# A change to a kernel

A Trainium2 kernel in raw Bass. Each change is traced through the code before it is run; then its result is given, and at the end why.

## The inputs

From the reference program:

~~~python
D_MODEL = 1024
BATCH = 1
SEQ = 512
DEPTH = 2
N_MIXERS = 2
HEAD_DIM = 64
N_HEADS = D_MODEL // HEAD_DIM
N_KV_HEADS = N_HEADS // 4
GROUP = N_HEADS // N_KV_HEADS
Q_DIM = N_HEADS * HEAD_DIM
KV_DIM = N_KV_HEADS * HEAD_DIM
QKV_DIM = Q_DIM + 2 * KV_DIM
WINDOW = 128
BLOCK = 128
ROT_DIM = HEAD_DIM // 4
ROPE_THETA = 500000.0
CONV_CH = D_MODEL
CONV_WIDTH = 31
D_FF = 2816
FFN_RES_WEIGHT = 0.5
NORM_EPS = 1e-6
LN_EPS = 1e-5
N_ATTN_LAYERS = (DEPTH + 1) // 2
N_CONV_LAYERS = DEPTH // 2
kernel_name = "hybrid_swa_sink_conformer_conv_macaron"
_drawn_inputs = setup_inputs
def setup_inputs(seed: int = 0) -> dict:
    key = jax.random.key(seed)
    ks = jax.random.split(key, 20)
    def nrm(k, shape, scale):
        return jax.random.normal(k, shape, jnp.float32) * scale
    na, nc = N_ATTN_LAYERS, N_CONV_LAYERS
    return {
        "x": nrm(ks[0], (BATCH, SEQ, D_MODEL), 1.0),
        "norm_pre": 1.0 + nrm(ks[1], (DEPTH, 3, D_MODEL), 0.05),
        "norm_post": 1.0 + nrm(ks[2], (DEPTH, 3, D_MODEL), 0.05),
        "w_ffn_in": nrm(ks[3], (DEPTH, 2, D_MODEL, 2 * D_FF), D_MODEL ** -0.5),
        "w_ffn_out": nrm(ks[4], (DEPTH, 2, D_FF, D_MODEL), D_FF ** -0.5),
        "attn_w_qkv": nrm(ks[5], (na, D_MODEL, QKV_DIM), D_MODEL ** -0.5),
        "attn_b_qkv": nrm(ks[6], (na, QKV_DIM), 0.02),
        "attn_w_o": nrm(ks[7], (na, Q_DIM, D_MODEL), Q_DIM ** -0.5),
        "attn_b_o": nrm(ks[8], (na, D_MODEL), 0.02),
        "attn_sinks": nrm(ks[9], (na, N_HEADS), 0.5),
        "conv_w_pw1": nrm(ks[10], (nc, D_MODEL, 2 * CONV_CH), D_MODEL ** -0.5),
        "conv_b_pw1": nrm(ks[11], (nc, 2 * CONV_CH), 0.02),
        "conv_w_dw": nrm(ks[12], (nc, CONV_WIDTH, CONV_CH), CONV_WIDTH ** -0.5),
        "conv_b_dw": nrm(ks[13], (nc, CONV_CH), 0.02),
        "conv_ln_g": 1.0 + nrm(ks[14], (nc, CONV_CH), 0.05),
        "conv_ln_b": nrm(ks[15], (nc, CONV_CH), 0.02),
        "conv_w_pw2": nrm(ks[16], (nc, CONV_CH, D_MODEL), CONV_CH ** -0.5),
        "conv_b_pw2": nrm(ks[17], (nc, D_MODEL), 0.02),
    }
def setup_inputs(seed=0):
    import zlib
    import numpy as np
    out = dict(_drawn_inputs(seed))
    spreads = {}
    factors = {'attn_sinks': 3.917, 'conv_b_pw1': 4.851, 'conv_ln_b': 5.182, 'conv_b_pw2': 3.273}
    for name, (base, spread) in spreads.items():
        noise = np.random.default_rng([zlib.crc32(name.encode()), seed]).standard_normal(out[name].shape)
        drawn = base * np.exp(spread * noise) if base else spread * noise
        out[name] = __import__('jax').numpy.asarray(drawn.astype(out[name].dtype))
    for name, factor in factors.items():
        out[name] = (out[name] * factor).astype(out[name].dtype)
    return out
~~~

## The kernel

This version passes the check below. Parts that the changes do not touch are left out, as marked.

~~~python
from contextlib import ExitStack
import numpy as np
import concourse.bass as bass
from concourse import mybir
F32 = mybir.dt.float32
F32R = mybir.dt.float32r
BF16 = mybir.dt.bfloat16
ALU = mybir.AluOpType
ACT = mybir.ActivationFunctionType
AX = mybir.AxisListType
P = 128
D = 1024
T = 512
KD = D // P
# ... lines 15 to 17 left out
HEADS, KV, HD = 16, 4, 64
GROUP = HEADS // KV
ROT, THETA = HD // 4, 500000.0
NB = T // P
CW = 31
RING = 4
# ... lines 24 to 26 left out
PH = 4
NT = T // PH
GC = P // PH
GROUPS = P // GC
HALF = P // 2
PAIRS = GROUPS // 2
# ... lines 33 to 41 stand in the diff
QKV_SLOTS, DOWN_SLOTS, PW1_SLOTS = 12, KD, 2 * KD
FFN0 = 0
QKV = FFN0 + FFN_SLOTS
WO = QKV + QKV_SLOTS
FFN1 = WO + DOWN_SLOTS
FFN2 = FFN1 + FFN_SLOTS
PW1 = FFN2 + FFN_SLOTS
PW2 = PW1 + PW1_SLOTS
# ... lines 50 to 61 left out
def build_program(nc, stream, xT, cols_in, rope_c, rope_s, ident_in, ident_b_in, mask_in, mats_in, conv_in,
                  u_dram, z_dram, outT):
    ctx = ExitStack()
    with ctx:
        def sb(name, shape, dt=F32):
            return ctx.enter_context(nc.sbuf_tensor(name, shape, dt))
        def sem(name):
            return ctx.enter_context(nc.semaphore(name))
        h = sb("h_resid", [P, KD, T])
        x_hi, x_lo = sb("x_hi", [P, KD, T], F32R), sb("x_lo", [P, KD, T], F32R)
        a_hi, a_lo = sb("a_hi", [P, BLK, T], F32R), sb("a_lo", [P, BLK, T], F32R)
        f = sb("f_out", [P, KD, T])
        raw = sb("w_raw", [P, RING, SLOT])
        w_hi, w_lo = sb("w_hi", [P, RING, SLOT], F32R), sb("w_lo", [P, RING, SLOT], F32R)
        side_hi, side_lo = sb("w_side_hi", [P, 2, SLOT], F32R), sb("w_side_lo", [P, 2, SLOT], F32R)
        G, U = sb("gate_tmp", [P, 2, T]), sb("up_tmp", [P, 2, T])
        ss = sb("sum_sq", [P, T])
        sq = sb("sq_tmp", [P, 2, T])
        r_pre = sb("r_pre", [P, T])
        cols = sb("cols", [P, N_COLS])
        rc, rs = sb("rope_cos", [P, T]), sb("rope_sin", [P, T])
        ident = sb("ident", [P, P])
        ident_b, mask = sb("ident_b", [P, P], BF16), sb("mask", [P, 2, 2 * P], BF16)
        ones = sb("ones", [P, 1])
        eps, tiny = sb("eps", [P, 2]), sb("tiny", [P, 2])
        qT = sb("qT", [P, KD, T])
        kT = sb("kT", [P, 2, T])
        V = sb("V", [P, NB, KV * HD])
        r_col, root_col = sb("r_col", [P, NB]), sb("root_col", [P, NB])
        mx, m_row, neg_m = sb("mx", [P, 2, 4]), sb("m_row", [P, 4]), sb("neg_m", [P, 2, 4])
        sink_in, sink_e = sb("sink_in", [P, 2, 4]), sb("sink_e", [P, 2, 4])
        row_sum, den = sb("row_sum", [P, 2, 4]), sb("den", [P, 2, 4])
        fv = f[:, :, :].rearrange("p a n -> p (a n)")
        prob = [fv[:, i * 1024:(i + 1) * 1024].rearrange("p (j k) -> p j k", j=4) for i in range(2)]
        probT = [fv[:, 2048 + i * 1024:2048 + (i + 1) * 1024].rearrange("p (kb c) -> p kb c", kb=2)
                 for i in range(2)]
        Vf = V[:, :, :].rearrange("p a n -> p (a n)")
        u = [Vf[:, i * T:(i + 1) * T] for i in range(2)]
        al = a_lo[:, :, :].bitcast(F32).rearrange("p a n -> p (a n)")
        ug = al[:, 0:2 * GROUPS * (PAD + NT)].rearrange("p (i g n) -> p i g n", i=2, g=GROUPS)
        conv_c = sb("conv_consts", [P, P + CONVS * GROUPS + NAT * (CW + 1) + P + PH - 1])
        same_q, b_dw = conv_c[:, 0:P], conv_c[:, P:P + CONVS * GROUPS]
        at = P + CONVS * GROUPS
        w_nat = [[conv_c[:, at + c * CW + i:at + c * CW + i + 1] for i in range(CW)] for c in range(NAT)]
        at += NAT * CW
        b_nat = [conv_c[:, at + c:at + c + 1] for c in range(NAT)]
        at += NAT
        phase = [conv_c[:, at + PH - 1 - q:at + PH - 1 - q + P] for q in range(PH)]
        extra = sb("tap_matrix", [P, SHIFTS * P])
# ... lines 111 to 137 stand in the diff
        WO_BANKS = 4, 5
        A_LAST, B_LAST, BCAST_LAST = (6, 7, 0), (1, 2, 3), bank[0]
        OUT_BANKS = 6, 7, 1, 2
        PE_OUT, PE_FULL = len(OUT_BANKS), 2
        gains = [G[:, :, :].rearrange("p a n -> p (a n)")[:, k * P:(k + 1) * P] for k in range(PE_OUT)]
        last_sq = sq[:, 1, :], sq[:, 0, :], U[:, 0, :]
# ... lines 144 to 160 left out
        s_evac = sem("slot_evacuated")
# ... lines 162 to 166 left out
        s_stat, s_root, s_diag = sem("sum_sq_done"), sem("root_done"), sem("rms_inverted")
        s_bc, s_rpre = sem("rms_broadcast"), sem("r_pre_ready")
# ... lines 169 to 176 left out
        s_sig, s_u = sem("gate_sigmoid"), sem("u_ready")
        s_mats = [sem(f"tap_matrix_loaded{i}") for i in range(MATS)]
        s_ud = [sem(f"u_in_dram{i}") for i in range(2)]
        s_ug = [sem(f"u_groups_loaded{i}") for i in range(2)]
        s_zd = [sem(f"z_in_dram{i}") for i in range(4)]
        s_y = [sem(f"y_loaded{j}") for j in range(KD)]
        s_bm = sem("bias_less_mean")
# ... lines 184 to 190 stand in the diff
        s_dl, s_var = sem("rest_mean_ready"), sem("var_ready")
        s_lroot, s_linv, s_lbc = sem("std_ready"), sem("std_inverted"), sem("mean_and_std_broadcast")
        s_z, s_zact, s_zhi, s_zlo = sem("z_normalised"), sem("z_activated"), sem("z_hi_ready"), sem("z_lo_ready")
        s_out = sem("out_stored")
        s_gain, s_fn = sem("gains_ready"), sem("f_normalised")
        s_sum, s_final = sem("residual_summed"), sem("output_ready")
        HALVES = slice(0, T // 2), slice(T // 2, T)
# ... lines 198 to 203 left out
        def _(sp):
# ... lines 205 to 223 left out
            def by_groups(dram, j):
                return dram[j, :, :].rearrange("(g c) (q n) -> (c q) g n", g=GROUPS, q=PH)
            def load_matrices(i):
                for k in range(MATS + PAIRS * (i - 1) if i else 0, min(MATS + PAIRS * i, PAIRS * CONVS)):
                    if i:
                        sp.wait_ge(s_cv, k - MATS + 1)
                    sp.dma_start(mats[k % MATS], mats_in[k // PAIRS, k % PAIRS, :, :]).then_inc(s_mats[k % MATS], 16)
            def store_u(i):
                sp.wait_ge(s_u, NAT + i + 1)
                sp.dma_start(u_dram[i, :, :], u[i % 2]).then_inc(s_ud[i % 2], 16)
            def load_groups(i):
                sp.wait_ge(s_ud[i % 2], 16 * (i // 2 + 1))
                if i >= 2:
                    sp.wait_ge(s_cv, PAIRS * (i - 1))
                sp.dma_start(ug[:, i % 2, :, PAD:], by_groups(u_dram, i)).then_inc(s_ug[i % 2], 16)
            def store_z(i):
                sp.wait_ge(s_zc, i + 1)
                sp.dma_start(by_groups(z_dram, i), zg[i]).then_inc(s_zd[i % 4], 16)
            def load_y(i):
                sp.wait_ge(s_zd[i % 4], 16 * (i // 4 + 1))
                sp.dma_start(y[:, NAT + i, :], z_dram[i, :, :]).then_inc(s_y[NAT + i], 16)
            conv_turn = (PW1 + 2 * RING) // RING
            loads(2, conv_turn)
            for j in range(KD):
                n = PW1 + 2 * RING + 2 * j
                load(n, n % RING)
                if j >= RING:
                    load_matrices(j - RING + 1)
                load(n + 1, (n + 1) % RING)
                if j == 0:
                    sp.wait_ge(s_root, 3 * 4 + 1)
                    load_matrices(0)
# ... lines 256 to 272 stand in the diff
                sp.dma_start(outT[m * P:(m + 1) * P, tok], h[:, m, tok]).then_inc(s_out, 16)
            for m in range(PE_FULL, KD):
                store(s_ha, PE_FULL, m, HALVES[0])
            for m in range(PE_OUT, KD):
                store(s_h, PE_OUT, m, HALVES[1])
            sp.wait_ge(s_out, 16 * (KD - PE_FULL + KD - PE_OUT + PE_OUT))
        @block.gpsimd
        def _(pool):
            pool.wait_ge(s_h0[KD - 1], 16)
            for dst, src in ((ident_b, ident_b_in), (ident, ident_in), (rc, rope_c), (rs, rope_s)):
                pool.dma_start(dst[:, :], src[:, :]).then_inc(s_const, 16)
# ... lines 284 to 300 left out
            for c in range(NAT):
# ... lines 302 to 304 left out
        def _(pe):
            def mm3(out, lw, lx, first, last):
                nc.tensor.matmul(out, lw[0], lx[0], start=first, stop=False)
# ... lines 308 to 315 left out
            def add_columns(src, first, last, blocks=range(NB)):
                for t in blocks:
                    ins = nc.tensor.matmul(STAT[:, t:t + 1], src[:, t * P:(t + 1) * P], ones[:, 0:1],
                                           start=(first and t == blocks[0]), stop=last, skip_group_check=True)
                return ins
            def broadcast(out=BCAST, blocks=range(NB)):
                for t in blocks:
                    ins = nc.tensor.matmul(out[:, t * P:(t + 1) * P], r_col[:, t:t + 1].broadcast_to([P, P]),
# ... lines 324 to 351 left out
            def four_slots(n0, x, out, hi_ready, lo_ready):
                for k in range(KD - 2):
                    pe.wait_ge(*hi_ready(k))
                    for s in range(RING):
                        if k == 0:
                            pe.wait_ge(s_lo, n0 + s + 1)
                            pe.wait_ge(s_evac, n0 + s - RING + 1)
# ... lines 359 to 369 left out
            def first_four(n0, sub):
# ... lines 371 to 373 left out
                def upper(k, tok):
                    for s in range(RING):
                        if k == 0 and tok == A:
                            pe.wait_ge(s_lo, n0 + s + 1)
                            if s == 0:
                                pe.wait_ge(s_evac0, 2 * sub)
                                pe.wait_ge(s_evac, n0 - RING)
# ... lines 381 to 387 left out
                for k in range(KD):
# ... lines 389 to 392 left out
                    if k == 4:
                        pe.wait_ge(s_diag, 3 * sub)
                        pe.wait_ge(s_evac, n0)
# ... lines 396 to 409 left out
            def first_body(n0, sub):
# ... lines 411 to 414 left out
                for s in range(2):
# ... lines 416 to 419 left out
                    for k in range(KD):
                        if (s, k) == (0, 3):
                            if sub:
                                pe.wait_ge(s_root, 3 * sub)
# ... lines 424 to 432 left out
            def body(n, s):
                pe.wait_ge(s_lo, n + 1)
                pe.wait_ge(s_evac, n + (1 - RING))
                for k in range(KD):
                    last = x_block(s, k)
                last.then_inc(s_mm, 1)
# ... lines 439 to 444 left out
            def down_slot(n, s, blocks=KD, ready=None):
                pe.wait_ge(s_lo, n + 1)
                pe.wait_ge(s_evac, n + (1 - RING))
                for k in range(blocks):
                    if ready:
                        pe.wait_ge(*ready(k))
# ... lines 451 to 453 left out
            def last_slot(n, s, blocks=KD):
                pe.wait_ge(s_lo, n + 1)
                pe.wait_ge(s_evac, n + (1 - RING))
# ... lines 457 to 461 left out
            def post_columns(sub, half):
                blocks = range(half * NB // 2, (half + 1) * NB // 2)
                pe.wait_ge(s_root, 3 * sub + 1 + half)
# ... lines 465 to 467 left out
                add_columns(sq[:, 1, :], False, True, blocks).then_inc(s_stat, 1)
            def last_two(n0, sub, blocks=KD):
# ... lines 470 to 476 left out
                pe.wait_ge(s_evac, n0 + 6)
                for i in range(2):
                    s = 2 + i
                    for k in range(blocks):
# ... lines 481 to 486 left out
                        if (i, k) == (1, 0):
                            pe.wait_ge(s_diag, 3 * sub + 2)
                            pe.wait_ge(s_rpre, sub + 1)
                            broadcast(BCAST, range(NB // 2)).then_inc(s_bc, 1)
# ... lines 491 to 503 left out
            def last_three(n0, blocks):
                A, B = HALVES
                sub = SUBS - 1
                for i in range(3):
                    s = 1 + i
                    pe.wait_ge(s_lo, n0 + 6 + i)
                    if i == 2:
                        pe.wait_ge(s_evac, n0 + 5)
# ... lines 512 to 515 left out
                for i in range(3):
                    s = 1 + i
                    for k in range(blocks):
                        last = mm3(bank[B_LAST[i]][:, B], (blk(w_hi, s, k), blk(w_lo, s, k)),
                                   (a_hi[:, k, B], a_lo[:, k, B]), k == 0, k == blocks - 1)
                        if (i, k) == (0, 4):
                            pe.wait_ge(s_root, 3 * sub + 1)
# ... lines 523 to 526 left out
                        if (i, k) == (1, 1):
                            pe.wait_ge(s_diag, 3 * sub + 2)
                            pe.wait_ge(s_rpre, sub + 1)
                            broadcast(BCAST, range(NB // 2)).then_inc(s_bc, 1)
                    last.then_inc(s_mm, 1)
            def output():
# ... lines 533 to 544 left out
                pe.wait_ge(s_root, 3 * sub + 2)
# ... lines 546 to 559 left out
                pe.wait_ge(s_evac, SLOTS)
# ... lines 561 to 577 left out
            def qkv(n0, sub):
# ... lines 579 to 582 left out
                for half in range(2):
                    n, s = n0 + 10 + half, 2 + half
                    pe.wait_ge(s_lo, n + 1)
                    for t in range(NB):
                        if half == 0 and t % 2 == 0:
                            pe.wait_ge(s_evac, n0 + 7 + t // 2)
# ... lines 589 to 600 left out
            def scores(t):
# ... lines 602 to 604 left out
                if t == 0:
                    pe.wait_ge(s_rpre, 2)
                if t == 1:
                    pe.wait_ge(s_evac, QKV + 10)
# ... lines 609 to 621 left out
            def attention():
# ... lines 623 to 631 left out
                def values(t):
# ... lines 633 to 635 left out
                    if t == 0:
                        pe.wait_ge(s_v, 2)
                        pe.wait_ge(s_evac, QKV + QKV_SLOTS)
# ... lines 639 to 676 left out
                for m in range(2, KD - 2):
                    down_slot(WO + m, m % RING)
                last_two(WO, 1)
            def convolution(n0, sub):
                def convolve(j, halves=range(PAIRS)):
                    if 0 in halves:
# ... lines 683 to 694 stand in the diff
                        for m in range(SHIFTS):
                            for odd, rows, out in ((0, 0, 0), (0, 1, 1), (1, 0, 1), (1, 1, 0)):
                                at, to = slice(rows * HALF, (rows + 1) * HALF), slice(out * HALF, (out + 1) * HALF)
                                block = odd * SHIFTS + m
                                last = nc.tensor.matmul(conv_out[j][to, odd, i * NT:(i + 1) * NT],
                                                        mats[k % MATS][at, block * HALF:(block + 1) * HALF],
                                                        ug[at, j % 2, 2 * i + odd, m:m + NT],
                                                        start=(m == 0), stop=(m == PAD), skip_group_check=True)
                        last.then_inc(s_cv, 1)
                def sum_groups(out, src, first, last):
                    for g in range(GROUPS):
                        ins = nc.tensor.matmul(out[:, 0:NT], same_q, src[:, g, :], start=(first and g == 0),
# ... lines 707 to 756 stand in the diff
                                           v[:, :], start=True, stop=True)
                return ins
            def layer_norm():
                pe.wait_ge(s_dl, 1)
                spread_phases(bank[6], dl).then_inc(s_lbc, 1)
# ... lines 762 to 780 left out
        def _(act):
# ... lines 782 to 793 left out
            def root_of(stat_count, at=slice(0, NB)):
# ... lines 795 to 797 left out
                nc.scalar.activation(root_col[:, at], STAT[:, at], ACT.Sqrt, bias=eps[:, 0:1], scale=1.0 / D
                                     ).then_inc(s_root, 1)
            def keep_r_pre(sub):
                act.wait_ge(s_bc, 3 * sub + 1)
                nc.scalar.activation(r_pre[:, :], BCAST[:, :], ACT.Copy).then_inc(s_rpre, 1)
            def sqrt_table():
                nc.scalar.activation(tiny[:, 0:1], eps[:, 0:1], ACT.Sqrt)
            def pair_steps(n, s, turn, q, chunk, first=False, second=True):
                if not first:
                    next_slot(n, s, turn)
                act.wait_ge(s_evac, n + 1)
# ... lines 809 to 811 left out
                nc.scalar.activation(a_hi[:, chunk, :], U[:, (s // 2) % 2, :], ACT.Copy).then_inc(s_ahi, 1)
                if second:
                    next_slot(n + 1, s + 1, turn)
            def down(n0, last_of=None):
# ... lines 816 to 822 left out
                for m in range(KD - 3 if final else KD - 2):
# ... lines 824 to 828 left out
                    act.wait_ge(s_evac, n + 1)
                    nc.scalar.activation(ss[:, :] if m == 0 else sq[:, m % 2, :], f[:, m, :], ACT.Square
                                         ).then_inc(s_fsq, 1)
                if final:
                    for k in range(PE_OUT):
                        ins = nc.scalar.activation(gains[k], ident[:, :], ACT.Copy, scale=col("post", sub * KD + k))
                    ins.then_inc(s_gain, 1)
# ... lines 836 to 842 left out
                for i in range(2):
# ... lines 844 to 846 left out
                    nc.scalar.activation(sq[:, i, HALVES[0]], f[:, 6 + i, HALVES[0]], ACT.Square).then_inc(s_fsq, 1)
            def last_boundary():
# ... lines 849 to 857 left out
                for i in range(3):
                    act.wait_ge(s_evac, SLOTS - 2 + i)
# ... lines 860 to 871 left out
            def boundary(sub, n0):
                root_of(3 * sub + 2, slice(0, NB // 2))
                for k in range(KD):
                    act.wait_ge(s_ha, KD * sub + k + 1)
                    x_part(sub + 1, k, HALVES[0], s_xa)
                    if k == 1:
                        for i in range(2):
                            act.wait_ge(s_evac, n0 - 1 + i)
# ... lines 880 to 911 left out
            def qkv(n0):
                for c in range(QKV_SLOTS):
# ... lines 914 to 916 left out
                    if 1 <= c <= 10:
                        act.wait_ge(s_evac, n)
                        dst = kT[:, c - 1, :] if c <= 2 else qT[:, c - 3, :]
                        nc.scalar.activation(dst, G[:, (c - 1) % 2, :], ACT.Identity, bias=col("b_qk", c - 1)
# ... lines 921 to 926 left out
            def exps(t):
# ... lines 928 to 930 left out
                for b in range(2):
                    for cc in range(2):
                        j = 2 * b + cc
                        nc.scalar.activation(prob[t % 2][:, j, 2 * P - keys(t // 4):],
                                             scored(bank[(4, 0)[t % 2] + b], t // 4)[:, cc, :], ACT.Exp,
                                             bias=neg_m[:, t % 2, j:j + 1], scale=HD ** -0.5,
# ... lines 937 to 957 left out
                    copy_blocks(t)
                out_hi(steps - 1)
            def conv(n0):
                def square(j):
                    act.wait_ge(s_zc, j + 1)
# ... lines 963 to 973 stand in the diff
                sqrt_table()
# ... lines 975 to 981 stand in the diff
                nc.scalar.activation(tiny[:, 1:2], eps[:, 0:1], ACT.Silu)
                for m in range(KD):
                    act.wait_ge(s_z, m + 1)
                    nc.scalar.activation(f[:, m, :].rearrange("p (n q) -> p q n", q=PH),
                                         y[:, m, :].rearrange("p (q n) -> p q n", q=PH), ACT.Silu,
                                         bias=col("ln_b", m), scale=col("ln_g", m)).then_inc(s_zact, 1)
# ... lines 988 to 992 left out
            for k in range(KD):
                at = slice(k * P, (k + 1) * P)
                act.wait_ge(s_h0[k], 16)
                x_part(0, k, slice(0, T), s_xhi)
# ... lines 997 to 1020 left out
        def _(dve):
            chain = [0]
            def link(ins):
                chain[0] += 1
                ins.then_inc(s_dve, 1)
# ... lines 1026 to 1034 left out
            def invert(count, at=slice(0, NB)):
                dve.wait_ge(s_root, count)
# ... lines 1037 to 1044 left out
            def add_h_square(sub, k):
# ... lines 1046 to 1048 left out
                nc.vector.tensor_tensor(f[:, 0, :], f[:, 0, :], f[:, k, :], ALU.add).then_inc(s_hacc, 1)
            def scale_to(dst, out, n, rpre=None):
                dve.wait_ge(s_mm, n + 1)
                if rpre:
                    dve.wait_ge(s_rpre, rpre)
                nc.vector.tensor_tensor(dst, out[:, :], r_pre[:, :], ALU.mult).then_inc(s_evac, 1)
            def pair_steps(n, s, q, chunk, rpre, out, first=False, second=True):
# ... lines 1056 to 1060 left out
                dve.wait_ge(s_evac, n + 2)
                dve.wait_ge(s_act, q + 1)
                nc.vector.tensor_tensor(U[:, p, :], U[:, p, :], G[:, p, :], ALU.mult).then_inc(s_prod, 1)
# ... lines 1064 to 1074 left out
            def evacuate(n, s, m, how):
                dve.wait_ge(s_mm, n + 1)
                to_f(s, m, how).then_inc(s_evac, 1)
            def add_f_square(sub, m):
# ... lines 1079 to 1081 left out
                nc.vector.tensor_tensor(ss[:, :], ss[:, :], sq[:, m % 2, :], ALU.add).then_inc(s_facc, 1)
# ... lines 1083 to 1087 left out
            def down(n0, how, last_of=None):
# ... lines 1089 to 1103 left out
                if final:
                    add_f_square(sub, 4)
                    for i in range(3):
                        dve.wait_ge(s_mm0, 2 * sub + 1 + i)
                        to_f(A_LAST[i], 5 + i, how, HALVES[0]).then_inc(s_evac0, 1)
                        if i:
                            dve.wait_ge(s_fsq, 10 * sub + 5 + i)
                            dve.wait_ge(s_facc, 7 * sub + 3 + i)
                            nc.vector.tensor_tensor(ss[:, HALVES[0]], ss[:, HALVES[0]], last_sq[i - 1][:, HALVES[0]],
                                                    ALU.add).then_inc(s_facc, 1)
# ... lines 1114 to 1122 left out
            def scale_by_rms(k, tok, out):
                nc.vector.tensor_tensor(f[:, k, tok], f[:, k, tok], out[:, tok], ALU.mult).then_inc(s_dve, 1)
                chain[0] += 1
            def add_residual(sub, k, tok, done):
                dve.wait_ge(s_dve, chain[0])
                nc.vector.scalar_tensor_tensor(out=h[:, k, tok], in0=f[:, k, tok], scalar=col("post", sub * KD + k),
                                               in1=h[:, k, tok], op0=ALU.mult, op1=ALU.add).then_inc(done, 1)
            def last_boundary():
                sub = SUBS - 1
                def for_tensor_engine(k, tok, out):
                    nc.vector.tensor_tensor(f[:, k, tok], f[:, k, tok], out[:, tok], ALU.mult).then_inc(s_fn, 1)
                def last_evacuated(i):
                    dve.wait_ge(s_mm, SLOTS - 2 + i)
                    to_f(B_LAST[i], 5 + i, "add", HALVES[1]).then_inc(s_evac, 1)
# ... lines 1137 to 1157 left out
            def boundary(sub, n0, how):
# ... lines 1159 to 1161 left out
                for k in range(KD):
                    scale_by_rms(k, A, BCAST)
                    add_residual(sub, k, A, s_ha)
                    if k == 1:
                        for i in range(2):
                            dve.wait_ge(s_mm, n0 - 1 + i)
                            to_f(B_BANKS[i], 6 + i, how, B).then_inc(s_evac, 1)
# ... lines 1169 to 1203 left out
            def qkv(n0):
                dve.wait_ge(s_const, CONSTS)
                def rotate(c):
# ... lines 1207 to 1210 left out
                    nc.vector.tensor_tensor(x, U[:, 0, :], U[:, 1, :], ALU.add).then_inc(s_rope, 1)
# ... lines 1212 to 1229 left out
                for t in range(NB):
                    nc.vector.scalar_tensor_tensor(out=V[:, t, :], in0=v_out(t),
                                                   scalar=r_col[:, t:t + 1],
                                                   in1=cols[:, COLS["b_v"]:COLS["b_v"] + 2 * P],
                                                   op0=ALU.mult, op1=ALU.add).then_inc(s_evac if t % 2 else s_v, 1)
            def maxima(t):
# ... lines 1236 to 1241 left out
                for b in range(2):
                    ins = nc.vector.reduce_max(mx[:, i, 2 * b:2 * b + 2],
                                               scored(bank[(4, 0)[i] + b], n),
                                               axis=AX.X)
                link(ins)
                link(nc.vector.scalar_tensor_tensor(out=m_row[:, :], in0=mx[:, i, :], scalar=HD ** -0.5,
                                                    in1=sinks, op0=ALU.mult, op1=ALU.max))
                nc.vector.tensor_scalar(neg_m[:, i, :], m_row[:, :], -1.0, None, ALU.mult)
                nc.vector.tensor_tensor(sink_in[:, i, :], sinks, m_row[:, :], ALU.subtract).then_inc(s_m, 1)
            def normalise(t):
                i = t % 2
                dve.wait_ge(s_exp, t + 1)
                link(nc.vector.tensor_tensor(den[:, i, :], row_sum[:, i, :], sink_e[:, i, :], ALU.add))
                link(nc.vector.reciprocal(den[:, i, :], den[:, i, :]))
                for j in range(4):
                    at = slice(2 * P - keys(t // 4), 2 * P)
                    ins = nc.vector.tensor_scalar(prob[i][:, j, at], prob[i][:, j, at], den[:, i, j:j + 1], None,
                                                  ALU.mult)
                ins.then_inc(s_p, 1)
# ... lines 1261 to 1278 left out
            def conv(n0):
                def gate(j):
                    dve.wait_ge(s_sig, j + 1)
                    if j < NAT:
                        nc.vector.scalar_tensor_tensor(out=u_nat[j][:, CW - 1:], in0=U[:, j % 2, :],
# ... lines 1284 to 1292 stand in the diff
                                                   op0=ALU.add, op1=ALU.mult).then_inc(s_u, 1)
                def by_pairs(z):
                    return z.rearrange("p (i odd) n -> p odd i n", odd=2)
                def convolved(j):
                    return conv_out[j][:, :, 0:PAIRS * NT].rearrange("p odd (i n) -> p odd i n", i=PAIRS)
                def bias_less_mean(j):
                    nc.vector.tensor_tensor(zg[j],
                                            b_dw[:, GROUPS * j:GROUPS * (j + 1), None].broadcast_to([P, GROUPS, NT]),
# ... lines 1301 to 1313 stand in the diff
                                            ALU.subtract).then_inc(s_zc, 1)
                def add_squares(j):
                    dve.wait_ge(s_zsq, j + 1)
                    if j >= 2:
                        dve.wait_ge(s_zsqadd, j - 1)
                    nc.vector.tensor_tensor(zsq_sum, zsq_sum, zsq[j % 2], ALU.add).then_inc(s_zsqadd, 1)
                def taps(k0, count):
                    for k in range(k0, k0 + count):
                        i, c = divmod(k, NAT)
                        if k == 0:
                            dve.wait_ge(s_u, NAT)
                            dve.wait_ge(s_zeros, 4 + NAT)
                        if i == 0:
                            ins = nc.vector.tensor_scalar(nat_acc[c], u_nat[c][:, 0:T], w_nat[c][0], b_nat[c],
                                                          ALU.mult, ALU.add)
                        else:
                            dve.wait_ge(s_tap, k - NAT + 1)
                            ins = nc.vector.scalar_tensor_tensor(out=nat_acc[c], in0=u_nat[c][:, i:i + T],
                                                                 scalar=w_nat[c][i], in1=nat_acc[c],
                                                                 op0=ALU.mult, op1=ALU.add)
                        ins.then_inc(s_tap, 1)
                    return k0 + count
                def direct_centred(c):
                    dve.wait_ge(s_tap, NAT * CW)
                    dve.wait_ge(s_m0bc, 1)
                    nc.vector.tensor_tensor(y[:, c, :].rearrange("p (q n) -> p q n", q=PH),
# ... lines 1340 to 1345 stand in the diff
                        n = n0 + 2 * j + e
# ... lines 1347 to 1390 stand in the diff
                dve.wait_ge(s_sqmm, 1)
                link(nc.vector.scalar_tensor_tensor(out=var[:, :], in0=STAT[:, 0:NT], scalar=1.0 / D, in1=dl_sq[:, :],
                                                    op0=ALU.mult, op1=ALU.subtract))
                nc.vector.tensor_scalar(var[:, :], var[:, :], 0.0, None, ALU.max).then_inc(s_var, 1)
                dve.wait_ge(s_lroot, 1)
                nc.vector.reciprocal(std[:, :], std[:, :]).then_inc(s_linv, 1)
                for m in range(KD):
                    if m >= NAT:
# ... lines 1399 to 1404 left out
                    nc.vector.tensor_tensor(y[:, m, :], y[:, m, :], bank[7][:, :], ALU.mult).then_inc(s_z, 1)
# ... lines 1406 to 1415 left out
            nc.vector.memset(U[:, 0, :], 0.0).then_inc(s_warm, 1)
# ... lines 1417 to 1432 left out
            for sub in HALF_WEIGHT:
                at = cols[:, COLS["post"] + sub * KD:COLS["post"] + (sub + 1) * KD]
                ins = nc.vector.tensor_scalar(at, at, 0.5, None, ALU.mult)
            ins.then_inc(s_half, 1)
# ... lines 1437 to 1468 left out
def tables():
# ... lines 1470 to 1472 left out
    rc, rs = np.ones((P, T), np.float32), np.zeros((P, T), np.float32)
# ... lines 1474 to 1481 left out
    return rc, rs, np.eye(P, dtype=np.float32), mask
# ... lines 1483 to 1502 left out
def kernel(x, norm_pre, norm_post, w_ffn_in, w_ffn_out, attn_w_qkv, attn_b_qkv, attn_w_o, attn_b_o, attn_sinks,
# ... lines 1504 to 1529 left out
    rc, rs, ident, mask = tables()
# ... lines 1531 to 1535 left out
    ins = {"stream": stream, "xT": np.ascontiguousarray(x[0].T), "cols_in": np.ascontiguousarray(col_in),
# ... lines 1537 to 1546 left out
~~~

## The check

Each version is built for the chip and then run in the instruction-level simulator with its race detector on. The run must end, and the outputs must be finite and agree with the reference within bounds. A version can fail by a data race, a semaphore race, a deadlock, NaN or inf, wrong values, a read of memory that it has not written, or a refusal by the build. The simulator fills memory that was never written with NaN and refuses most reads of bytes that still belong to an earlier tile. The race detector takes semaphore waits and drains, with what follows from them, as order. Queue order serves between TensorE's matmuls and transposes, except in the row-tile case below; on another engine it does not order a compute instruction's write after an earlier compute instruction's read, whatever the distance. It also counts as data races, when nothing orders them, two engines on one PSUM bank and 32-partition quadrant, reads included; two matmuls from different row tiles of one tiling mode into one bank and quadrant; and two Pool instructions in which different Q7 cores both read or both write the same 16 partitions, the cores being counted from each operand's start partition. A wait on an engine's compute instruction covers its earlier compute instructions. Most reads of SBUF or PSUM bytes last written under another tensor's name are refused, padding included.

## Change 1, to the kernel above

~~~diff
--- before.py
+++ after.py
@@ -33,9 +33,9 @@
 SHIFTS = (CW - 2 + PH) // PH + 1
 PAD = SHIFTS - 1
 TAPS = SHIFTS * PH
-NAT = 2
+NAT = 1
 CONVS = KD - NAT
-EARLY = 4
+EARLY = 3
 SUBS = 6
 HALF_WEIGHT = (0, 2, 3, 5)
 FFN_SLOTS = 2 * KF + KD * len(FFN_GROUPS)
@@ -111,27 +111,28 @@
         spare = extra[:, 0:2 * T]
         swapped = [*(a_lo[:, k, :].bitcast(F32) for k in range(KD)), spare[:, 0:T], spare[:, T:2 * T]]
         MAT = 2 * SHIFTS * HALF
-        extra2 = sb("tap_matrix2", [P, MAT])
-        mats = [*(fv[:, i * MAT:(i + 1) * MAT] for i in range(3)), extra[:, :], extra2[:, :]]
+        last_z = sb("z_last", [P, T])
+        mats = [*(fv[:, i * MAT:(i + 1) * MAT] for i in range(3)), extra[:, :]]
         MATS = len(mats)
         kf = kT[:, :, :].rearrange("p a n -> p (a n)")
         zg = [z.rearrange("p (g n) -> p g n", g=GROUPS) for z in
-              (kf[:, 0:T], kf[:, T:2 * T], rc[:, :], rs[:, :], U[:, 1, :], G[:, 1, :])]
+              (kf[:, 0:T], kf[:, T:2 * T], rc[:, :], rs[:, :], U[:, 1, :], G[:, 1, :], last_z[:, :])]
         zsq_sum, *zsq = [z.rearrange("p (g n) -> p g n", g=GROUPS) for z in (G[:, 0, :], U[:, 0, :], ss[:, :])]
         m0, dl, var = sb("mean_early", [P, NT]), sb("mean_rest", [P, NT]), sb("var", [P, NT])
         dl_sq, std = m0, var
-        early = sq[:, 0, :].rearrange("p (j n) -> p j n", j=EARLY)
+        early = sq[:, 0, :].rearrange("p (j n) -> p j n", n=NT)
+        rest = sq[:, 1, :].rearrange("p (g n) -> p g n", g=GROUPS)
         y = qT
         yv = y[:, :, :].rearrange("p a n -> p (a n)")
         u_nat = [yv[:, NAT * T + c * (CW - 1 + T):NAT * T + (c + 1) * (CW - 1 + T)] for c in range(NAT)]
         nat_acc = [y[:, KD - NAT + c, :] for c in range(NAT)]
-        nat_sq, nat_sum = nat_acc, sq[:, 1, :]
+        nat_sq = nat_acc
         first_raw = qT[:, :, :].rearrange("p a n -> p (a n)").rearrange("p (s n) -> p s n", s=RING)
         warm = U[:, 0, :].bitcast(BF16)
         two_banks = [ctx.enter_context(nc.psum_tensor(f"bank{i}{i + 1}", [P, 2, T], F32)) for i in range(0, 8, 2)]
         pair = two_banks[3]
         bank = [two_banks[i // 2][:, i % 2, :] for i in range(8)]
-        conv_out = [two_banks[i] for i in (3, 2, 3, 2, 3, 0)]
+        conv_out = [two_banks[i] for i in (3, 3, 3, 3, 3, 0, 1)]
         STAT, BCAST, BCAST_B = bank[4], bank[5], bank[0]
         FIRST_BANKS = 6, 7, 2, 3
         A_BANKS, B_BANKS = (6, 7), (0, 1)
@@ -184,7 +185,7 @@
         s_cv, s_zg = sem("group_convolved"), sem("z_groups_ready")
         s_early = sem("early_groups_added")
         s_tap, s_m0bc, s_nat = sem("tap_added"), sem("early_mean_broadcast"), sem("direct_chunk_centred")
-        s_nsq, s_nsum = sem("direct_chunk_squared"), sem("direct_chunks_added")
+        s_nsq, s_rest = sem("direct_chunk_squared"), sem("rest_added")
         s_m0mm, s_m0, s_zc = sem("early_mean_summed"), sem("early_mean_ready"), sem("z_centred")
         s_zsq, s_sqmm, s_dlmm = sem("z_squared"), sem("z_sq_summed"), sem("rest_summed")
         s_zsqadd = sem("z_sq_added")
@@ -256,17 +257,18 @@
                 if j >= NAT:
                     store_u(j - NAT)
                     load_groups(j - NAT)
-            load_matrices(CONVS - 1)
+            load_matrices(KD - RING + 1)
             for i in range(EARLY):
                 store_z(i)
             sp.wait_ge(s_nat, NAT)
             for i in range(EARLY):
                 load_y(i)
-            store_z(4)
+            for i in range(EARLY, CONVS - 1):
+                store_z(i)
+                load_y(i)
+            store_z(CONVS - 1)
             sp.wait_ge(s_sqmm, 1)
-            load_y(4)
-            store_z(5)
-            load_y(5)
+            load_y(CONVS - 1)
             loads(conv_turn + PW1_SLOTS // RING, SLOTS // RING)
             def store(done, first, m, tok):
                 sp.wait_ge(done, (SUBS - 1) * KD + m - first + 1)
@@ -683,12 +685,10 @@
                         pe.wait_ge(s_ug[j % 2], 16 * (j // 2 + 1))
                         if j == 0:
                             pe.wait_ge(s_zeros, 4)
-                        if j == 1:
-                            pe.wait_ge(s_rpre, sub + 1)
-                        if j >= 2:
-                            pe.wait_ge(s_zg, j - 1)
-                        if j == CONVS - 1:
-                            pe.wait_ge(s_evac, n0 + 14)
+                        if j <= EARLY + 1:
+                            pe.wait_ge(s_zg, j) if j else pe.wait_ge(s_evac, n0 + 2)
+                        else:
+                            pe.wait_ge(s_evac, n0 + PW1_SLOTS - (2 if j < CONVS - 1 else 0))
                     for i in halves:
                         k = PAIRS * j + i
                         pe.wait_ge(s_mats[k % MATS], 16 * (k // MATS + 1))
@@ -707,50 +707,40 @@
                                                stop=(last and g == GROUPS - 1))
                     return ins
                 def sum_early():
-                    pe.wait_ge(s_zg, EARLY)
+                    pe.wait_ge(s_rpre, sub + 1)
                     for j in range(EARLY):
                         pe.wait_ge(s_early, j + 1)
                         last = nc.tensor.matmul(BCAST[:, 0:NT], same_q, early[:, j, :], start=(j == 0),
                                                 stop=(j == EARLY - 1))
                     last.then_inc(s_m0mm, 1)
-                def sum_rest(j):
-                    pe.wait_ge(s_zc, j + 1)
-                    sum_groups(BCAST, zg[j], False, j == CONVS - 1).then_inc(s_dlmm, 1)
-                def sum_direct(out, src, ready, first):
-                    pe.wait_ge(s_nsum, ready)
+                def sum_direct(out, src):
                     for q in range(PH):
                         ins = nc.tensor.matmul(out[:, 0:NT], phase[q], src[:, q * NT:(q + 1) * NT],
-                                               start=(first and q == 0), stop=False)
+                                               start=(q == 0), stop=False)
                     return ins
-                def sum_squares(added):
-                    if added:
-                        pe.wait_ge(s_root, 3 * sub + 1)
-                        sum_direct(STAT, nat_sq[0], 2, True)
-                        pe.wait_ge(s_zsqadd, CONVS - 2)
-                        sum_groups(STAT, zsq_sum, False, False)
-                        return
-                    pe.wait_ge(s_zsq, CONVS)
-                    sum_groups(STAT, zsq[(CONVS - 1) % 2], False, True).then_inc(s_sqmm, 1)
                 first_body(n0, sub)
-                body(n0 + 6, 2)
-                for i in range(EARLY):
-                    for n in range(2 * i + 7, 2 * i + 9):
+                for i in range(EARLY + 1):
+                    for n in range(2 * i + 6, 2 * i + 8):
                         body(n0 + n, n % RING)
+                    if i == EARLY:
+                        sum_early()
                     convolve(i)
-                body(n0 + 15, 3)
-                sum_early()
-                convolve(4, range(0, 1))
+                body(n0 + 14, 2)
                 pe.wait_ge(s_m0, 1)
                 spread_phases(BCAST, m0).then_inc(s_m0bc, 1)
-                convolve(4, range(1, 2))
-                convolve(5, range(0, 1))
+                body(n0 + 15, 3)
+                convolve(4)
                 pe.wait_ge(s_nat, NAT)
-                sum_direct(BCAST, nat_sum, 1, True).then_inc(s_dlmm, 1)
-                sum_rest(4)
-                convolve(5, range(1, 2))
-                sum_squares(True)
-                sum_rest(5)
-                sum_squares(False)
+                sum_direct(BCAST, y[:, 0, :]).then_inc(s_dlmm, 1)
+                convolve(5)
+                pe.wait_ge(s_root, 3 * sub + 1)
+                pe.wait_ge(s_nsq, NAT)
+                sum_direct(STAT, nat_sq[0])
+                convolve(6)
+                pe.wait_ge(s_rest, CONVS - EARLY - 1)
+                sum_groups(BCAST, rest, False, True).then_inc(s_dlmm, 1)
+                pe.wait_ge(s_zsqadd, CONVS - 1)
+                sum_groups(STAT, zsq_sum, False, True).then_inc(s_sqmm, 1)
             def spread_phases(out, v):
                 for q in range(PH):
                     ins = nc.tensor.matmul(out[:, q * NT:(q + 1) * NT], ident[:, q:q + 1].broadcast_to([P, P]),
@@ -963,11 +953,21 @@
                     if j >= 3:
                         act.wait_ge(s_zsqadd, j - 2)
                     nc.scalar.activation(zsq[j % 2] if j else zsq_sum, zg[j], ACT.Square).then_inc(s_zsq, 1)
+                def biased(j):
+                    act.wait_ge(s_cv, PAIRS * (j + 1))
+                    if j > EARLY:
+                        act.wait_ge(s_u, KD)
+                    for g in range(GROUPS):
+                        ins = nc.scalar.activation(zg[j][:, g, :], conv_out[j][:, g % 2, g // 2 * NT:(g // 2 + 1) * NT],
+                                                   ACT.Identity, bias=b_dw[:, GROUPS * j + g:GROUPS * j + g + 1])
+                    ins.then_inc(s_zg, 1)
                 for j in range(KD):
                     for e in range(2):
                         n = n0 + 2 * j + e
                         if n >= n0 + RING - 1:
                             next_slot(n, n % RING, n // RING)
+                        if e == 0 and j >= RING:
+                            biased(j - RING)
                     act.wait_ge(s_evac, n + 1)
                     g = G[:, j % 2, :]
                     nc.scalar.activation(g, g, ACT.Sigmoid, bias=col("b_pw1", KD + j)).then_inc(s_sig, 1)
@@ -975,7 +975,11 @@
                 for c in range(NAT):
                     act.wait_ge(s_nat, c + 1)
                     nc.scalar.activation(nat_sq[c], y[:, c, :], ACT.Square).then_inc(s_nsq, 1)
-                for i in range(CONVS):
+                biased(4)
+                for i in range(EARLY):
+                    square(i)
+                biased(5)
+                for i in range(EARLY, CONVS):
                     square(i)
                 act.wait_ge(s_var, 1)
                 nc.scalar.activation(std[:, :], var[:, :], ACT.Sqrt, bias=eps[:, 1:2]).then_inc(s_lroot, 1)
@@ -1284,9 +1288,10 @@
                                                        scalar=col("b_pw1", j), in1=G[:, j % 2, :],
                                                        op0=ALU.add, op1=ALU.mult).then_inc(s_u, 1)
                         return
-                    if j >= NAT + 2:
-                        dve.wait_ge(s_ud[j % 2], 16 * ((j - NAT) // 2))
-                    nc.vector.scalar_tensor_tensor(out=u[j % 2].rearrange("p (q n) -> p n q", q=PH),
+                    i = j - NAT
+                    if i >= 2:
+                        dve.wait_ge(s_ud[i % 2], 16 * (i // 2))
+                    nc.vector.scalar_tensor_tensor(out=u[i % 2].rearrange("p (q n) -> p n q", q=PH),
                                                    in0=U[:, j % 2, :].rearrange("p (n q) -> p n q", q=PH),
                                                    scalar=col("b_pw1", j),
                                                    in1=G[:, j % 2, :].rearrange("p (n q) -> p n q", q=PH),
@@ -1301,13 +1306,9 @@
                                             m0[:, None, :].broadcast_to([P, GROUPS, NT]), ALU.subtract
                                             ).then_inc(s_bm, 1)
                 def centred(j):
-                    dve.wait_ge(s_bm, j - EARLY + 1)
+                    dve.wait_ge(s_bm, 1)
                     dve.wait_ge(s_cv, PAIRS * (j + 1))
                     nc.vector.tensor_tensor(by_pairs(zg[j]), convolved(j), by_pairs(zg[j]), ALU.add).then_inc(s_zc, 1)
-                def biased(j):
-                    dve.wait_ge(s_cv, PAIRS * (j + 1))
-                    bias = b_dw[:, GROUPS * j:GROUPS * (j + 1), None].broadcast_to([P, GROUPS, NT])
-                    nc.vector.tensor_tensor(by_pairs(zg[j]), convolved(j), by_pairs(bias), ALU.add).then_inc(s_zg, 1)
                 def centre(j):
                     dve.wait_ge(s_zg, j + 1)
                     nc.vector.tensor_tensor(zg[j], zg[j], m0[:, None, :].broadcast_to([P, GROUPS, NT]),
@@ -1340,6 +1341,12 @@
                                             nat_acc[c].rearrange("p (n q) -> p q n", q=PH),
                                             BCAST.rearrange("p (q n) -> p q n", q=PH), ALU.subtract
                                             ).then_inc(s_nat, 1)
+                def add_rest(j):
+                    dve.wait_ge(s_zc, j + 1)
+                    if j > EARLY + 1:
+                        dve.wait_ge(s_rest, j - EARLY - 1)
+                    nc.vector.tensor_tensor(rest, rest if j > EARLY + 1 else zg[EARLY], zg[j], ALU.add
+                                            ).then_inc(s_rest, 1)
                 k = 0
                 for j in range(KD):
                     for e in range(2):
@@ -1347,44 +1354,39 @@
                         if n >= n0 + RING - 1:
                             next_slot(n, n % RING)
                         scale_to((U, G)[e][:, j % 2, :], bank[FIRST_BANKS[n - n0] if n < n0 + RING else n % RING], n, 5)
-                        if (j, e) == (KD - 1, 0):
-                            k = taps(k, 6)
-                            biased(3)
-                        elif e == 0 and j >= RING:
-                            k = taps(k, 11)
-                            biased(j - RING)
-                        elif e == 0 and j == RING - 1:
+                        if e == 0 and RING <= j < RING + EARLY:
                             k = taps(k, 4)
-                        if e == 0 and j >= RING:
                             dve.wait_ge(s_zg, j - RING + 1)
                             nc.vector.reduce_sum(early[:, j - RING, :], zg[j - RING].rearrange("p g n -> p n g"),
                                                  axis=AX.X).then_inc(s_early, 1)
+                        if (j, e) == (KD - 1, 0):
+                            for i in range(EARLY):
+                                centre(i)
+                            direct_centred(0)
                     gate(j)
                     if 2 <= j < KD - 1:
-                        k = taps(k, 3 if j == 2 else 4)
+                        k = taps(k, (3, 5, 4, 4, 3)[j - 2])
+                    if j == KD - 2:
+                        dve.wait_ge(s_m0mm, 1)
+                        nc.vector.tensor_scalar(m0[:, :], BCAST[:, 0:NT], 1.0 / (EARLY * P), None, ALU.mult
+                                                ).then_inc(s_m0, 1)
+                        dve.wait_ge(s_m0, 1)
                 assert k == NAT * CW
-                dve.wait_ge(s_m0mm, 1)
-                nc.vector.tensor_scalar(m0[:, :], BCAST[:, 0:NT], 1.0 / (EARLY * P), None, ALU.mult
-                                        ).then_inc(s_m0, 1)
-                dve.wait_ge(s_m0, 1)
-                for c in range(NAT):
-                    centre(c)
-                for c in range(NAT):
-                    direct_centred(c)
-                for i in range(NAT, EARLY):
-                    centre(i)
-                dve.wait_ge(s_nat, NAT)
-                nc.vector.tensor_tensor(nat_sum, y[:, 0, :], y[:, 1, :], ALU.add).then_inc(s_nsum, 1)
-                bias_less_mean(4)
-                dve.wait_ge(s_nsq, NAT)
-                nc.vector.tensor_tensor(nat_sq[0], nat_sq[0], nat_sq[1], ALU.add).then_inc(s_nsum, 1)
-                centred(4)
+                centre(3)
+                bias_less_mean(6)
                 for i in range(1, EARLY):
                     add_squares(i)
-                bias_less_mean(5)
+                centre(4)
+                add_rest(4)
+                add_squares(3)
+                centre(5)
+                add_rest(5)
                 add_squares(4)
-                centred(5)
-                dve.wait_ge(s_dlmm, 1 + CONVS - EARLY)
+                add_squares(5)
+                centred(6)
+                add_rest(6)
+                add_squares(6)
+                dve.wait_ge(s_dlmm, 2)
                 nc.vector.tensor_scalar(dl[:, :], BCAST[:, 0:NT], 1.0 / D, None, ALU.mult).then_inc(s_dl, 1)
                 dve.wait_ge(s_dl, 1)
                 link(nc.vector.tensor_tensor(dl_sq[:, :], dl[:, :], dl[:, :], ALU.mult))
~~~

### Trace

1. Hunks in order.
- Constants: `NAT` 2→1, so `CONVS` = 7; `EARLY` 4→3.
- Buffers: `extra2` goes, `MATS` = 4; new `last_z` is `zg[6]`; new `rest` = `sq[:, 1, :]`; `conv_out` = pairs (3,3,3,3,3,0,1), that is banks 6/7 five times, then 0/1, then 2/3.
- Semaphores: `s_nsum` replaced by `s_rest`.
- SP: `load_matrices(5)`; new order of `store_z`/`load_y` for 3..6.
- PE `convolve`: new waits on `s_zg`, `s_evac`.
- PE: `sum_early` waits `s_rpre`; new order of bodies, convolutions and sums into `BCAST`, `STAT`.
- ACT: new `biased(j)`, PSUM to `zg[j]`, increments `s_zg`; tail reordered.
- DVE `gate`: index `i = j - NAT`; `centred` waits `s_bm` 1; `biased` removed; `add_rest`; new loop and tail.

2. Constants. `SHIFTS` = 33//4+1 = 9, `NT` = 128, `GROUPS` = 4, `PAIRS` = 2, `MAT` = 1152. Three matrices take 3456 of the 4096 columns of `fv`. SBUF shrinks by 4608 − 2048 bytes. Taps: 3+5+4+4+3 = 19, plus 4 at j = 4, 5, 6 = 12; 31 = `NAT * CW`, the assert holds.

3. Matrices. `load_matrices(0)` loads k 0..3; call i loads k = 2i+2, 2i+3, waiting `s_cv` ≥ k−3. In-loop calls 1..4 at j = 4..7 give k 4..11; call 5 gives 12, 13 = all 14. Can SP block PE? At j = 4, SP issues `load(PW1+16)`, waits `s_cv` 1, 2: `convolve(0)`, which follows bodies 6, 7 and needs `load_groups(0)` from j = 1. At j = 7 it waits `s_cv` 7, 8: `convolve(3)`, needing `load_groups(3)` from j = 4 and k 6, 7 from j = 5. Call 5 waits 9, 10: `convolve(4)`, with k 8, 9 from j = 6. `load_groups(6)` at j = 7 waits `s_cv` 10, same source. Each need is issued earlier; `load` itself is left out.

4. PSUM pair 6/7. `convolve(0)` waits `s_evac` n0+2, the DVE evacuations of `FIRST_BANKS` 6, 7. `convolve(j)`, j = 1..4, waits `s_zg` j, ACT's last read in `biased(j-1)`, and a wait covers the earlier three. `convolve(5)` on banks 0/1 waits n0+14: slots 12, 13 used banks 0, 1. `convolve(6)` on 2/3 waits n0+16. Closed. `spread_phases(bank[6], dl)` waits `s_dl`, after DVE `centre(4)` with `s_zg` 5.

5. Cycles ACT/PE/DVE. `biased(0)` at ACT j = 4 waits `s_cv` 2; bodies 6, 7 need `next_slot` 2, 3, issued by j = 1. `next_slot(n0+9)` follows `biased(0)` and body 9 follows `convolve(0)`: consistent. `biased(3)` at j = 7 precedes `next_slot(n0+15)`; PE runs `convolve(3)` before bodies 14, 15. `sum_early` needs `s_early` 3 from DVE (6,0), which needs `biased(2)`, after `convolve(2)`. DVE at (7,0) waits `s_m0bc`, issued after body 14 and `s_m0` (DVE j = 6). `s_zg` reaches 6 through biased 0..5; `centre(5)` asks 6. `s_zc` order: 0, 1, 2, 3, 4, 5, `centred(6)` = 7. `square(3)` waits `s_zsqadd` 1, which needs only `s_zsq` 2. `centre(4)` needs `biased(4)`, issued before the squares; `centre(5)` needs `biased(5)`, after `square(2)`. `s_zsqadd` reaches 6, `s_rest` 3, `s_dlmm` 2. No cycle shows.

6. `biased` into aliased bytes. `zg[4]` = `U[:, 1, :]`, last read by `gate(7)`; `act.wait_ge(s_u, KD)` orders it. `zg[5]` = `G[:, 1, :]`, written by ACT's sigmoid 7 and read by `gate(7)`, under the same wait. Scalar bias pointers and PSUM fp32 reads are legal on ScalarE. `centre(j)` after `reduce_sum` of `zg[j]`: `s_early` → `sum_early` → `s_m0mm`, waited by DVE at j = 6. `zsq_sum` (`G[:,0]`) and `zsq[0]` (`U[:,0]`): `U[:,0]` is last read by `gate(6)`, covered by `s_zc`.

7. `BCAST`. `sum_early` writes; DVE reads after `s_m0mm`; `spread_phases` waits `s_m0`; `direct_centred` reads after `s_m0bc`; `sum_direct` waits `s_nat`. Between its start and `sum_groups(BCAST, rest, ...)` nothing starts in bank 5: the old `conv_out` on pair 2 is gone. `STAT` likewise. The mean: chunk 0 centred plus `rest` = zg 3+4+5+6; the early three centred sum to zero; /D is right.

8. `PE` count: `pe.wait_ge(s_rest, CONVS - EARLY - 1)` = 3, matching `add_rest(4,5,6)`. `add_rest` chains on `s_rest` and `s_zc`. First write of `rest`: earlier users of `sq[:,1,:]` belong to the previous boundary, ordered through `s_root`/`s_rpre` in lines left out.

9. `y` aliasing. `u_nat[0]` = `yv[512:1054]`, chunks 1–2; `nat_acc[0]` = `nat_sq[0]` = `y[:, 7, :]`. `load_y(0..2)` writes chunks 1–3 after `s_nat` 1, past all taps. `load_y(3..5)` writes 4–6, unaliased. `load_y(6)` writes chunk 7 after `s_sqmm`, past PE's read of `nat_sq`. `s_zd`: slot i%4, waits 16·(i//4+1); `store_z(4)` on slot 0 follows `load_y(0)`'s wait, so 32 is unambiguous; the same holds for 5 and 6.

10. `dl_sq` = `m0`: last read by `bias_less_mean(6)`, waited through `s_bm`; PE's read through `s_m0bc`. `bias_less_mean(6)` reads `m0` after `s_m0`. Closed.

11. `zsq` reuse. `square(j)` waits `s_zsqadd` j−2: `square(5)` overwrites `zsq[1]` after `add_squares(3)`, count 3; `square(6)` after `add_squares(4)`, count 4. Matches.

12. Late readers of `y[:, 0, :]`. PE reads it in `sum_direct`; DVE overwrites it in normalisation after `s_dlmm` 2. ACT's square of it precedes `s_zsq`. `store_z(i)` reads `U[:,1]`, `G[:,1]`; later writers follow `s_y` waits in lines left out.

13. `gate`/`u`. `gate(j)` writes `u[i % 2]`, `store_u(i)` waits `s_u` i+2 = gate j = i+1. `gate` i ≥ 2 waits `s_ud` 16·(i//2): i = 2 needs `store_u(0)` at SP j = 1; i = 6 needs `store_u(4)` at SP j = 5, behind `s_cv` 4 and `load_groups(3)`'s `s_cv` 4, all before `gate(7)`. `gate(5)` needs `store_u(2)` at j = 3. `s_ud[0]` ≥ 16 at DVE: the second increment needs `gate(3)` itself; unambiguous.

14. `ug` within `a_lo` and the `s_zeros` count: `4 + NAT` follows the Pool loop over `NAT`; those lines are left out. `BCAST` read by ACT `keep_r_pre` is covered by `s_rpre`. `taps` j = 2 needs `s_u` 1, met. `reduce_sum` into `early` overwrites `sq[:,0,:]` after `s_zg`, an ACT increment covering ACT's earlier work.

15. Row tiles in `convolve` are unchanged in form. DVE reading banks 2/3 in `centred(6)` and ACT reading 0/1 or 6/7 never share a bank; ACT's `biased(5)` on banks 0/1 follows DVE's evacuation through `s_cv` 12.

16. Weighing. No printed line gives a certain fault: counts match, banks are handed over by waits, no cycle appears. The riskiest new access is ACT's write of `zg[4]` and `zg[5]` over `U[:,1]`, `G[:,1]`, closed by `act.wait_ge(s_u, KD)`; next is the fivefold reuse of banks 6/7, closed by `s_zg` j. A race in the omitted lines stays possible. The forecast is a pass.

Verdict before the run: it passes the check (chance of passing: 66 in 100).

### Result

The version passed the check. It also gave the right result on a Trainium2 chip.

## Why change 1 passed

A near version failed with a data race:

~~~text
RaceCondition: Single-core race (core 0)
WRITE(V) without proper synchronization with prior op READ(V) that updates u_in_dram0 to 16, but this WRITE only waited on u_in_dram0 >= 0. The prior op is SDMA packets on HWDGE queue of SP (qSPDynamicHW) engines 0,1,2,3,4,5,6,7,8,9,10,11,12,13,14,15 (#254 on engine 0).
Prior Instruction I-133 :  SP DMACopy wait:S[u_ready]>=2 out=[dt.float32@u_scratch_set:[[512, 128], [1, 512]]] in=[dt.float32@V_set:[[1024, 128], [1, 512]]] queue=qSPDynamicHW mode=Copy oob_is_err=True cce_op=AluOpType.bypass single_packet=False ant_dge_precooked=True  update:S[u_in_dram0]+=16
[cut]
~~~

From that version to this one:

~~~diff
--- before.py
+++ after.py
@@ -1289,7 +1289,8 @@
                                                        op0=ALU.add, op1=ALU.mult).then_inc(s_u, 1)
                         return
-                    if j >= NAT + 2:
-                        dve.wait_ge(s_ud[j % 2], 16 * ((j - NAT) // 2))
-                    nc.vector.scalar_tensor_tensor(out=u[j % 2].rearrange("p (q n) -> p n q", q=PH),
+                    i = j - NAT
+                    if i >= 2:
+                        dve.wait_ge(s_ud[i % 2], 16 * (i // 2))
+                    nc.vector.scalar_tensor_tensor(out=u[i % 2].rearrange("p (q n) -> p n q", q=PH),
                                                    in0=U[:, j % 2, :].rearrange("p (n q) -> p n q", q=PH),
                                                    scalar=col("b_pw1", j),
~~~

The easiest place to break was the two-slot buffer `u`, two halves of `V`, which DVE's `gate(j)` writes and SP's `store_u(i)` reads with i = j − `NAT`. SP indexes by i: `u[i % 2]`, `s_ud[i % 2]`. The old `gate` indexed by j. With `NAT` = 2 the parities of i and j agree, which protected the old kernel; with `NAT` = 1 they are opposite.

In the near version `store_u(0)` waits `s_u` ≥ 2, met by `gate(1)`, and reads `u[0]`, while `gate(1)` wrote `u[1]`. `gate(2)` then writes `u[0]`, and `j >= NAT + 2` is false for j = 2, so it has no `s_ud` wait. The message matches: I-133 waits `u_ready` ≥ 2, reads `V`, raises `u_in_dram0` to 16, and the write waited on ≥ 0. The writer is cut from the message, but the code fixes it: `gate(2)` is the only write to `u[0]` without an `s_ud` wait, since `gate(4)` and `gate(6)` wait for `s_ud[0]` to reach 16 and 32.

The rule is the message's: a DVE write over what an SP DMA reads needs a semaphore wait from which that read's completion follows. The Trainium skill, "DMA: Bandwidth & Descriptors", adds that only the full 16 marks completion. With `i = j - NAT`, `gate(2)` writes `u[1]`, and `gate(3)` rewrites `u[0]` only after `dve.wait_ge(s_ud[i % 2], 16 * (i // 2))`, here `s_ud[0]` ≥ 16. The near version on a chip: not run.

The trace in hindsight. The forecast was right. Step 13 decided it: it paired `gate` j = i+1 with `store_u(i)` and followed the `s_ud` waits. Step 16 ranked other accesses as riskier than this slot, where the near version failed.

Step 10 is false in calling `bias_less_mean(6)` the last reader of `m0`: `centre(4)` and `centre(5)` read it later. The write of `dl_sq` is still ordered after them, because `add_rest(5)` waits for `s_zc` to reach 6. Step 2 undercounts the SBUF saving: `conv_c` also loses 28 columns, 112 bytes. Neither slip bears on the verdict.

Steps 3, 8, 12 and 14 rested on left-out lines: `load`, the earlier users of `sq[:, 1, :]`, the later writers of `U[:, 1, :]` and `G[:, 1, :]`, and the `s_zeros` count. The pass settles these for the race detector; the separate chip run gave the right result.

To carry over. When a constant that offsets one loop index from another changes parity, as `NAT` did from 2 to 1, list for the first trips which slot and semaphore each engine picks with `% 2`. Check that writer and DMA reader name the same slot, and that its first reuse waits on that DMA's full count.
